# A change to a kernel

A Trainium2 kernel in Tile for eight cores. Each change is traced through the code before it is run; then its result is given, and at the end why.

## The inputs

From the reference program:

~~~python
D_MODEL = 1024
BATCH = 1
SEQ = 512
DEPTH = 1
M_HEADS = 4
M_V_WIDTH = 2 * D_MODEL
M_QK_WIDTH = D_MODEL
M_DV = M_V_WIDTH // M_HEADS
M_DK = M_QK_WIDTH // M_HEADS
M_CHUNK = 128
CONV_K = 4
A_HEADS = D_MODEL // 128
A_DH = 64
A_QK_WIDTH = A_HEADS * 2 * A_DH
A_V_WIDTH = A_HEADS * 2 * A_DH
Q_BLOCK = 128
REL_BUCKETS = 32
REL_MAX_DIST = 128
EPS = 1e-6
SPLITS = (M_QK_WIDTH, M_QK_WIDTH, M_V_WIDTH, M_V_WIDTH, M_V_WIDTH, M_HEADS, M_HEADS,
          A_QK_WIDTH, A_QK_WIDTH, A_V_WIDTH, A_V_WIDTH, D_MODEL, D_MODEL)
N_IN = 3 * M_QK_WIDTH - M_QK_WIDTH + 3 * M_V_WIDTH + 2 * M_HEADS + 2 * A_QK_WIDTH + 2 * A_V_WIDTH + 2 * D_MODEL
kernel_name = "hybrid_mlstm_diffattn_gated_block"
_drawn_inputs = setup_float32
def setup_float32(seed: int = 0) -> dict:
    key = jax.random.key(0)
    ks = jax.random.split(key, 24)
    nrm = jax.random.normal
    f32 = jnp.float32
    x = nrm(ks[0], (BATCH, SEQ, D_MODEL), f32)
    c = nrm(ks[1], (BATCH, D_MODEL), f32)
    norm_g = 1.0 + 0.05 * nrm(ks[2], (DEPTH, D_MODEL), f32)
    w_ada = 0.5 * D_MODEL ** -0.5 * nrm(ks[3], (DEPTH, D_MODEL, 3 * D_MODEL), f32)
    b_ada = 0.02 * nrm(ks[4], (DEPTH, 3 * D_MODEL), f32)
    w_in = D_MODEL ** -0.5 * nrm(ks[5], (DEPTH, D_MODEL, N_IN), f32)
    b_i = 0.1 * nrm(ks[6], (DEPTH, M_HEADS), f32)
    b_f = jnp.linspace(3.0, 6.0, M_HEADS, dtype=f32)[None] + 0.1 * nrm(ks[7], (DEPTH, M_HEADS), f32)
    b_if = jnp.concatenate([b_i, b_f], axis=-1)
    conv_w = CONV_K ** -0.5 * nrm(ks[8], (DEPTH, CONV_K, 2 * M_QK_WIDTH), f32)
    conv_b = 0.02 * nrm(ks[9], (DEPTH, 2 * M_QK_WIDTH), f32)
    mnorm_g = 1.0 + 0.05 * nrm(ks[10], (DEPTH, M_V_WIDTH), f32)
    w_proj_m = M_V_WIDTH ** -0.5 * nrm(ks[11], (DEPTH, M_V_WIDTH, D_MODEL), f32)
    lam_q1 = 0.1 * nrm(ks[12], (DEPTH, A_DH), f32)
    lam_k1 = 0.1 * nrm(ks[13], (DEPTH, A_DH), f32)
    lam_q2 = 0.1 * nrm(ks[14], (DEPTH, A_DH), f32)
    lam_k2 = 0.1 * nrm(ks[15], (DEPTH, A_DH), f32)
    anorm_g = 1.0 + 0.05 * nrm(ks[16], (DEPTH, A_V_WIDTH), f32)
    w_proj_a = A_V_WIDTH ** -0.5 * nrm(ks[17], (DEPTH, A_V_WIDTH, D_MODEL), f32)
    w_out = D_MODEL ** -0.5 * nrm(ks[18], (DEPTH, D_MODEL, D_MODEL), f32)
    rel_bias = 0.5 * nrm(ks[19], (REL_BUCKETS, A_HEADS), f32)
    final_g = 1.0 + 0.05 * nrm(ks[20], (D_MODEL,), f32)
    return {"x": x, "c": c, "norm_g": norm_g, "w_ada": w_ada, "b_ada": b_ada, "w_in": w_in,
            "b_if": b_if, "conv_w": conv_w, "conv_b": conv_b, "mnorm_g": mnorm_g, "w_proj_m": w_proj_m,
            "lam_q1": lam_q1, "lam_k1": lam_k1, "lam_q2": lam_q2, "lam_k2": lam_k2, "anorm_g": anorm_g,
            "w_proj_a": w_proj_a, "w_out": w_out, "rel_bias": rel_bias, "final_g": final_g}
def setup_float32(seed=0):
    import zlib
    import numpy as np
    out = dict(_drawn_inputs(seed))
    spreads = {}
    factors = {'norm_g': 5.159,
     'b_ada': 4.244,
     'conv_b': 186.133,
     'mnorm_g': 8.0,
     'lam_q1': 8.0,
     'lam_k1': 5.171,
     'lam_q2': 64.0,
     'lam_k2': 8.0,
     'anorm_g': 8.0,
     'rel_bias': 3.319}
    for name, (base, spread) in spreads.items():
        noise = np.random.default_rng([zlib.crc32(name.encode()), seed]).standard_normal(out[name].shape)
        drawn = base * np.exp(spread * noise) if base else spread * noise
        out[name] = __import__('jax').numpy.asarray(drawn.astype(out[name].dtype))
    for name, factor in factors.items():
        out[name] = (out[name] * factor).astype(out[name].dtype)
    return out
def setup_inputs():
    return {k: jnp.asarray(v).astype(jnp.bfloat16) for k, v in setup_float32(0).items()}
~~~

## The kernel

This version passes the check below.

~~~python
import math
import numpy as np
import concourse.bass as bass
from concourse import mybir
BF = mybir.dt.bfloat16
F32 = mybir.dt.float32
I32 = mybir.dt.int32
ALU = mybir.AluOpType
ACT = mybir.ActivationFunctionType
AX = mybir.AxisListType
GROUPS = [list(range(8))]
EPS = 1e-6
BIG = 1e30
ALL8 = ("core_a", "core_b", "hbm")
def input_shard_spec():
    return {
        "w_ada": (None, None, ALL8),
        "b_ada": (None, ALL8),
        "mnorm_g": (None, ALL8),
        "anorm_g": (None, ALL8),
        "rel_bias": (None, ALL8),
    }
def _t5_bucket(n):
    max_exact = 16
    nf = np.maximum(n, 1).astype(np.float32)
    large = max_exact + (
        np.log(nf / np.float32(max_exact)) / np.float32(math.log(128 / max_exact)) * np.float32(16)
    ).astype(np.int32)
    large = np.minimum(large, 31)
    return np.where(n < max_exact, n, large)
def _const_pack():
    import ml_dtypes
    r = np.arange(128)
    ident = (r[:, None] == r[None, :]).astype(np.float32)
    anti = (r[:, None] == 127 - r[None, :]).astype(np.float32)
    tri = (r[:, None] <= r[None, :]).astype(np.float32)
    sel = ((r[:, None] % 64) == (r[None, :] % 64)).astype(np.float32) / 1024.0
    mask = np.where(r[:, None] > r[None, :], BIG, 0.0).astype(np.float32)
    pack = np.concatenate([ident, sel, anti, tri, mask], axis=1).astype(ml_dtypes.bfloat16)
    m = np.arange(640)
    rel = 511 - m
    oh = np.zeros((33, 640), np.float32)
    buck = _t5_bucket(np.maximum(rel, 0))
    for i in range(640):
        if rel[i] >= 0:
            oh[buck[i], i] = 1.0
        else:
            oh[32, i] = 1.0
    return pack, oh.astype(ml_dtypes.bfloat16)
def kernel(tc, ins, outs):
    nc = tc.nc
    pack_np, oh_np = _const_pack()
    pack_d = nc.inline_tensor(pack_np, name="cpack")
    oh_d = nc.inline_tensor(oh_np, name="onehot")
    pid = nc.sync.partition_id()
    hd = pid // 2
    pidv = nc.vector.partition_id()
    hdv = pidv // 2
    from contextlib import ExitStack
    with ExitStack() as st:
        P = st.enter_context(tc.tile_pool(name="sb", bufs=1))
        R2 = st.enter_context(tc.tile_pool(name="rot", bufs=2))
        PS = st.enter_context(tc.tile_pool(name="ps", bufs=1, space=bass.MemoryType.PSUM))
        ET = mybir.EngineType
        st.enter_context(tc.manual_schedule(engines={ET.PE, ET.Activation, ET.DVE, ET.SP}))
        DR = st.enter_context(tc.tile_pool(name="dr", bufs=1, space=bass.MemoryType.DRAM))
        def sb(shape, dt, name, tag=None):
            return P.tile(shape, dt, name=name, **({"tag": tag} if tag else {}))
        def pa(name):
            return PS.tile([128, 512], F32, name=name, tag="a", bufs=4)
        def pb(name):
            return PS.tile([128, 512], F32, name=name, tag="b", bufs=4)
        def bfv(t, b):
            return t[:].bitcast(BF).rearrange("p (b c) -> p b c", b=b)
        V, S, G, T = nc.vector, nc.scalar, nc.gpsimd, nc.tensor
        cp = sb([128, 640], BF, "cp")
        S.dma_start(out=cp[:, 0:256], in_=pack_d[:, 0:256])
        ident = cp[:, 0:128]
        anti = cp[:, 256:384]
        maskb = cp[:, 512:640]
        prm = sb([32, 128], BF, "prm")
        S.dma_start(out=prm[0:8, :], in_=ins["c"][0].rearrange("(r p) -> r p", p=128))
        ohs = sb([33, 640], BF, "ohs")
        tabc = sb([33, 1], BF, "tabc")
        V.memset(tabc[:], -BIG)
        xs = sb([128, 512], BF, "xs")
        for h in range(2):
            nc.sync.dma_start(
                out=xs[64 * h : 64 * h + 64, :], in_=ins["x"][0][bass.ds(64 * pid, 64), 512 * h : 512 * h + 512]
            )
        ada = sb([128, 8, 384], BF, "ada", "r6")
        adv = ins["w_ada"][0].rearrange("(k p) n -> p k n", p=128)
        for q in range(4):
            nc.sync.dma_start(out=ada[:, 2 * q : 2 * q + 2, :], in_=adv[:, 2 * q : 2 * q + 2, :])
        S.dma_start(out=prm[8:16, :], in_=ins["norm_g"][0].rearrange("(r p) -> r p", p=128))
        S.dma_start(out=prm[16:19, :], in_=ins["b_ada"][0].rearrange("(r p) -> r p", p=128))
        xt = sb([128, 4, 1024], BF, "xt", "r8")
        xv = ins["x"][0].rearrange("(i p) n -> p i n", p=128)
        for i in range(4):
            nc.sync.dma_start(out=xt[:, i, :], in_=xv[:, i, :])
        warm = sb([128, 512], BF, "warm")
        V.memset(warm[:], 0.0)
        wt = sb([128, 1], F32, "wt")
        V.memset(wt[:], 0.0)
        S.activation(wt[:], wt[:], ACT.Exp)
        onesf = sb([128, 128], F32, "onesf")
        V.memset(onesf[:], 1.0)
        vext = sb([128, 4, 257], BF, "vext")
        V.memset(vext[:, :, 256:257], 1.0)
        raws = [sb([128, 515], BF, f"raw{f}") for f in range(4)]
        for f in range(4):
            V.memset(raws[f][:, 0:3], 0.0)
        zero4 = sb([128, 4], F32, "zero4")
        V.memset(zero4[:], 0.0)
        lfp = sb([128, 4], F32, "lfp")
        V.memset(lfp[:, 0:1], 0.0)
        self_ = sb([128, 128], F32, "self")
        V.tensor_copy(self_[:], cp[:, 128:256])
        def dummies(n, name):
            t = pb("warm" + name)
            for i in range(n):
                T.matmul(t[:], lhsT=warm[:, 0:128], rhs=warm[:], start=True, stop=True)
        def rsqrt(x, n, name, out=None):
            out = x if out is None else out
            y = R2.tile([128, n], F32, name="rq_y" + name, tag="rqy" + name)
            t = R2.tile([128, n], F32, name="rq_t" + name, tag="rqt" + name)
            xh = R2.tile([128, n], F32, name="rq_x" + name, tag="rqx" + name)
            V.tensor_single_scalar(y[:].bitcast(I32), x.bitcast(I32), 1, ALU.logical_shift_right)
            V.tensor_scalar(y[:].bitcast(I32), y[:].bitcast(I32), -1.0, 1597463007.0, ALU.mult, ALU.add)
            V.tensor_scalar_mul(xh[:], x, -0.5)
            for it in range(2):
                if n == 1:
                    V.tensor_scalar(t[:], y[:], y[:], xh[:], ALU.mult, ALU.mult)
                else:
                    V.tensor_mul(t[:], y[:], y[:])
                    V.tensor_mul(t[:], t[:], xh[:])
                V.scalar_tensor_tensor(out if it == 1 else y[:], t[:], 1.5, y[:], ALU.add, ALU.mult)
        def gather(out_ap, in_ap, stream, pattern, rearr=False):
            with tc.collective(replica_groups=GROUPS, shared_outs=[out_ap], sems=1, stream=stream) as cc:
                (recv,) = cc.sems
                kw = {"rearrange": pattern} if rearr else {"repeat": pattern}
                inc = cc.remote_dma_broadcast_einops(out_ap, in_ap, remote_sem=recv, **kw)
                cc.wait_inc(recv, inc, acquire=[out_ap])
        dummies(7, "0")
        p = pb("prmt")
        T.transpose(bfv(p, 1)[:, 0, 0:8], prm[0:8, :], ident[0:8, 0:8])
        cc0 = sb([128, 8], F32, "cc0")
        V.tensor_copy(cc0[:], bfv(p, 1)[:, 0, 0:8])
        th = sb([128, 8], F32, "cth")
        S.activation(th[:], cc0[:], ACT.Tanh, scale=0.5)
        ch = sb([128, 8], F32, "ch")
        V.tensor_scalar_mul(ch[:], cc0[:], 0.5)
        cact = sb([128, 8], F32, "cact")
        V.scalar_tensor_tensor(cact[:], th[:], 1.0, ch[:], ALU.add, ALU.mult)
        chl = sb([128, 8, 2], BF, "chl")
        V.tensor_copy(chl[:, :, 0], cact[:])
        V.tensor_sub(chl[:, :, 1], cact[:], chl[:, :, 0])
        j0 = R2.tile([128, 512], BF, name="jx0", tag="junk")
        xss = sb([128, 1], F32, "xss")
        S.activation(j0[:], xs[:], ACT.Square, accum_out=xss[:])
        dummies(2, "a")
        ssr = pb("ssr")
        T.matmul(ssr[:, 0:64], lhsT=xss[:].to_broadcast([128, 128]), rhs=self_[:, 0:64], start=True, stop=True)
        mpk = sb([128, 67], F32, "mpk")
        xr = sb([128, 64], F32, "xr")
        V.tensor_scalar_add(xr[:], ssr[:, 0:64], EPS)
        rsqrt(xr[:], 64, "x", mpk[:, 0:64])
        p = pb("modp")
        for q in range(4):
            for j in range(3):
                c0 = 8 * j + 2 * q
                for k in range(2 * q, 2 * q + 2):
                    T.matmul(
                        p[:, c0 : c0 + 2],
                        lhsT=ada[:, k, 128 * j : 128 * j + 128],
                        rhs=chl[:, k, :],
                        start=k == 2 * q,
                        stop=k == 2 * q + 1,
                    )
            if q < 3:
                dummies(1, f"m{q}")
        pp = pb("prmt2")
        T.transpose(bfv(pp, 1)[:, 0, 0:19], prm[0:19, :], ident[0:19, 0:19])
        pc = sb([128, 19], F32, "pc")
        V.tensor_copy(pc[:], bfv(pp, 1)[:, 0, 0:19])
        msum = sb([128, 3], F32, "msum")
        V.reduce_sum(msum[:], p[:, 0:24].rearrange("p (j q) -> p j q", j=3), axis=AX.X)
        V.tensor_add(mpk[:, 64:67], msum[:], pc[:, 16:19])
        modg = sb([128, 8, 67], F32, "modg")
        gather(modg[:], mpk[:], "mod", "R p f -> S p R f")
        rrep = modg[:, :, 0:64]
        wA = sb([128, 8, 1024], BF, "wA", "r16b")
        w_q, w_k, w_vg = wA[:, :, 0:256], wA[:, :, 256:512], wA[:, :, 512:904]
        V.tensor_copy(w_q[0:1, 0, 0:1], mpk[0:1, 64:65])
        xT = [pa(f"xT{i}") for i in range(4)]
        for i in range(4):
            for k in range(8):
                T.transpose(
                    bfv(xT[k // 2], 2)[:, k % 2, 128 * i : 128 * i + 128],
                    xt[:, i, 128 * k : 128 * k + 128],
                    ident,
                )
        dummies(3, "1")
        win = ins["w_in"][0].rearrange("(k p) n -> p k n", p=128)
        def wload(tile_ap, off, width, k0=0, k1=8):
            nc.sync.dma_start(out=tile_ap, in_=win[:, k0:k1, bass.ds(off, width)])
        for q in range(2):
            wload(w_q[:, 4 * q : 4 * q + 4, :], 256 * hd, 256, 4 * q, 4 * q + 4)
            wload(w_k[:, 4 * q : 4 * q + 4, :], 1024 + 256 * hd, 256, 4 * q, 4 * q + 4)
        nc.sync.dma_start(out=tabc[0:32, :], in_=ins["rel_bias"][:, :])
        nc.sync.dma_start(out=ohs[:], in_=oh_d[:, :])
        rrow = sb([1, 640], BF, "rrow")
        TT = sb([128, 512], BF, "TT")
        w_qa = sb([128, 8, 128], BF, "w_qa")
        wload(w_qa[:], 8200 + 128 * pid, 128)
        w_ka = sb([128, 8, 128], BF, "w_ka")
        wload(w_ka[:], 9224 + 128 * pid, 128)
        prm2 = sb([83, 128], BF, "prm2")
        nc.sync.dma_start(out=prm2[0:64, :], in_=ins["conv_w"][0].rearrange("t (r p) -> (t r) p", p=128))
        nc.sync.dma_start(out=prm2[64:80, :], in_=ins["conv_b"][0].rearrange("(r p) -> r p", p=128))
        nc.sync.dma_start(out=prm2[80:82, :], in_=ins["mnorm_g"][0].rearrange("(r p) -> r p", p=128))
        nc.sync.dma_start(out=prm2[82:83, :], in_=ins["anorm_g"][0].rearrange("(r p) -> r p", p=128))
        wload(w_vg[:, :, 0:256], 2048 + 256 * pid, 256)
        wload(w_vg[:, :, 256:384], 10248 + 128 * pid, 128)
        nc.sync.dma_start(out=w_vg[:, :, 384:392], in_=win[:, :, 8192:8200])
        bif = sb([128, 8], BF, "bif")
        nc.sync.dma_start(out=bif[:], in_=ins["b_if"][0].partition_broadcast(128))
        nc.sync.dma_start(out=cp[:, 256:640], in_=pack_d[:, 256:640])
        lams = sb([128, 4, 64], BF, "lams")
        for i, n in enumerate(("lam_q1", "lam_k1", "lam_q2", "lam_k2")):
            nc.sync.dma_start(out=lams[:, i, :], in_=ins[n][0].partition_broadcast(128))
        mod = sb([128, 24], F32, "mod")
        V.tensor_copy(mod[:].rearrange("p (r j) -> p r j", r=8), modg[:, :, 64:67])
        Acol = sb([128, 8], F32, "Acol")
        V.scalar_tensor_tensor(Acol[:], mod[:, 8:16], 1.0, pc[:, 8:16], ALU.add, ALU.mult)
        xrt = sb([128, 8, 512], F32, "xrt", "r16")
        hT = sb([128, 8, 512], BF, "hT")
        for k in range(8):
            V.tensor_mul(
                xrt[:, k, :].rearrange("p (r t) -> p r t", r=8),
                bfv(xT[k // 2], 2)[:, k % 2, :].rearrange("p (r t) -> p r t", r=8),
                rrep,
            )
            if k in (5, 7):
                V.tensor_scalar(
                    hT[:, k, :], xrt[:, k, :], Acol[:, k : k + 1], mod[:, k : k + 1], ALU.mult, ALU.add
                )
            else:
                S.activation(
                    hT[:, k, :], xrt[:, k, :], ACT.Identity, bias=mod[:, k : k + 1], scale=Acol[:, k : k + 1]
                )
        def proj_feat(w, c0, name):
            ps = pa(name)
            for k in range(8):
                T.matmul(ps[:], lhsT=w[:, k, c0 : c0 + 128], rhs=hT[:, k, :], start=k == 0, stop=k == 7)
            return ps
        def proj_tok(w, n, i, name):
            ps = pa(name)
            for k in range(8):
                T.matmul(
                    ps[:, 0:n],
                    lhsT=hT[:, k, 128 * i : 128 * i + 128],
                    rhs=w[:, k, 0:n],
                    start=k == 0,
                    stop=k == 7,
                )
            return ps
        pp = [pb(f"qk{f}") for f in range(4)]
        for k in range(8):
            for f in range(4):
                w = w_q if f < 2 else w_k
                c0 = 128 * (f % 2)
                T.matmul(pp[f][:], lhsT=w[:, k, c0 : c0 + 128], rhs=hT[:, k, :], start=k == 0, stop=k == 7)
        for f in range(4):
            (S.copy if f % 2 else V.tensor_copy)(raws[f][:, 3:515], pp[f][:])
        for c0 in (0, 320):
            p = pb("rp")
            T.matmul(p[0:1, 0:320], lhsT=tabc[:], rhs=ohs[:, c0 : c0 + 320], start=True, stop=True)
            S.copy(rrow[:, c0 : c0 + 320], p[0:1, 0:320])
        qaT = sb([128, 512], BF, "qaT")
        ps = proj_feat(w_qa, 0, "qa")
        S.mul(qaT[:], ps[:], 0.125)
        kaT = sb([128, 512], BF, "kaT")
        ps = proj_feat(w_ka, 0, "ka")
        S.copy(kaT[:], ps[:])
        p = pb("prm2t")
        T.transpose(bfv(p, 1)[:, 0, 0:83], prm2[:, :], ident[0:83, 0:83])
        p2 = sb([128, 83], F32, "p2")
        V.tensor_copy(p2[:], bfv(p, 1)[:, 0, 0:83])
        cw = sb([128, 4, 4], F32, "cw")
        cwv = p2[:, 0:64].rearrange("p (t r) -> p t r", t=4)
        V.tensor_scalar_mul(cw[:, :, 0:2], cwv[:, :, bass.ds(2 * hdv, 2)], 0.5)
        V.tensor_scalar_mul(cw[:, :, 2:4], cwv[:, :, bass.ds(2 * hdv + 8, 2)], 0.5)
        cb = sb([128, 4], F32, "cb")
        V.tensor_scalar_mul(cb[:, 0:2], p2[:, bass.ds(2 * hdv + 64, 2)], 0.5)
        V.tensor_scalar_mul(cb[:, 2:4], p2[:, bass.ds(2 * hdv + 72, 2)], 0.5)
        gcol = sb([128, 3], F32, "gcol")
        V.tensor_scalar_mul(gcol[:, 0:2], p2[:, 80:82], 0.5)
        V.tensor_scalar_mul(gcol[:, 2:3], p2[:, 82:83], 0.5 * 0.8)
        rra = rrow[:]
        nc.sync.dma_start(out=TT[:], in_=bass.AP(tensor=rra.tensor, offset=rra.offset, ap=[[640, 1], [1, 128], [1, 512]]))
        wG = sb([128, 8, 384], BF, "wG", "r6")
        wload(wG[:, :, 0:128], 11272 + 128 * pid, 128)
        w_o = sb([128, 8, 256], BF, "w_o")
        wload(w_o[:], 4096 + 256 * pid, 256)
        wload(wG[:, :, 128:256], 13320 + 128 * pid, 128)
        w_z = sb([128, 8, 256], BF, "w_z")
        wload(w_z[:], 6144 + 256 * pid, 256)
        wload(wG[:, :, 256:384], 12296 + 128 * pid, 128)
        w_pa = sb([128, 8, 1024], BF, "w_pa", "r16b")
        nc.sync.dma_start(out=w_pa[:], in_=ins["w_proj_a"][0].rearrange("(k p) n -> p k n", p=128))
        wpv = ins["w_proj_m"][0].rearrange("(r f p) n -> p f r n", f=2, p=128)
        w_pm = []
        for f in range(2):
            t = sb([128, 8, 1024], BF, f"w_pm{f}", "r16" if f == 0 else None)
            nc.sync.dma_start(out=t[:], in_=wpv[:, f])
            w_pm.append(t)
        w_out = sb([128, 8, 1024], BF, "w_out")
        nc.sync.dma_start(out=w_out[:], in_=ins["w_out"][0].rearrange("(k p) n -> p k n", p=128))
        fg = sb([128, 512], BF, "fg")
        for h in range(2):
            nc.sync.dma_start(
                out=fg[64 * h : 64 * h + 64, :],
                in_=ins["final_g"][512 * h : 512 * h + 512].partition_broadcast(64),
            )
        vas = sb([128, 4, 128], BF, "vas")
        gts = sb([128, 4, 8], F32, "gts")
        diag = sb([128, 4, 4, 128], BF, "diag", "r4")
        def vproj(i):
            ps = proj_tok(w_vg, 392, i, f"v{i}")
            V.tensor_add(gts[:, i, :], ps[:, 384:392], bif[:])
            S.copy(vext[:, i, 0:256], ps[:, 0:256])
            S.copy(vas[:, i, :], ps[:, 256:384])
            for j in range(4):
                V.tensor_scalar_mul(diag[:, i, j, :], ident, cw[:, j, i : i + 1])
        nm = sb([128, 4, 2], F32, "nm")
        ll = sb([128, 4, 2], F32, "ll")
        rl = sb([128, 4, 2], F32, "rl")
        aas, pts = {}, {}
        def logits(i):
            W = 128 * (i + 1)
            for m in range(2):
                ps = pb(f"L{i}{m}")
                T.matmul(ps[:, 0:W], lhsT=anti, rhs=TT[:, 384 - 128 * i : 512], start=True, stop=False)
                T.matmul(
                    ps[:, 0:W],
                    lhsT=qaT[64 * m : 64 * m + 64, 128 * i : 128 * i + 128],
                    rhs=kaT[64 * m : 64 * m + 64, 0:W],
                    start=False,
                    stop=True,
                )
                V.reduce_max(nm[:, i, m : m + 1], ps[:, 0:W], axis=AX.X, negate=True)
                pt = R2.tile([128, 512], BF, name=f"pt{m}", tag=f"pt{m}")
                S.activation(
                    pt[:, 0:W], ps[:, 0:W], ACT.Exp, bias=nm[:, i, m : m + 1], accum_out=ll[:, i, m : m + 1]
                )
                pts[i, m] = pt
        def combine(i):
            W = 128 * (i + 1)
            V.reciprocal(rl[:, i, :], ll[:, i, :])
            cc_ = R2.tile([128, 1], F32, name="cc_", tag="cc_")
            V.scalar_tensor_tensor(cc_[:], ll[:, i, 0:1], rl[:, i, 1:2], nlam[:], ALU.mult, ALU.mult)
            aa = sb([128, W], BF, f"aa{i}")
            V.scalar_tensor_tensor(aa[:], pts[i, 1][:, 0:W], cc_[:], pts[i, 0][:, 0:W], ALU.mult, ALU.add)
            aas[i] = aa
        aT = sb([128, 4, 4, 128], BF, "aT")
        def atrans(i):
            tp = pb(f"at{i}")
            for kb in range(i + 1):
                T.transpose(bfv(tp, 8)[:, kb, :], aas[i][:, 128 * kb : 128 * kb + 128], ident)
            S.copy(aT[:, i, 0 : i + 1, :], bfv(tp, 8)[:, 0 : i + 1, :])
        qk = []
        def conv(f):
            ps = pa(f"cv{f}")
            for j in range(4):
                T.matmul(ps[:], lhsT=diag[:, f, j, :], rhs=raws[f][:, j : j + 512], start=j == 0, stop=j == 3)
            tq = R2.tile([128, 512], BF, name="tq", tag="tq")
            S.activation(tq[:], ps[:], ACT.Tanh, bias=cb[:, f : f + 1])
            zq = R2.tile([128, 512], BF, name="zq", tag="zq")
            S.activation(zq[:], ps[:], ACT.Identity, bias=cb[:, f : f + 1])
            o = sb([128, 512], BF, f"qkc{f}")
            V.scalar_tensor_tensor(o[:], tq[:], 1.0, zq[:], ALU.add, ALU.mult)
            qk.append(o)
        nlam = sb([128, 1], F32, "nlam")
        lj = sb([128, 2, 64], F32, "lj")
        ls = sb([128, 2], F32, "ls")
        le = sb([128, 2], F32, "le")
        vproj(0)
        vproj(1)
        for i in range(2):
            V.tensor_mul(lj[:, i, :], lams[:, 2 * i, :], lams[:, 2 * i + 1, :])
        V.reduce_sum(ls[:], lj[:], axis=AX.X)
        S.activation(le[:], ls[:], ACT.Exp)
        V.scalar_tensor_tensor(nlam[:], le[:, 1:2], -(0.8 - 0.6), le[:, 0:1], ALU.add, ALU.subtract)
        logits(3)
        vproj(2)
        combine(3)
        logits(2)
        vproj(3)
        trif = sb([128, 128], F32, "trif")
        V.tensor_copy(trif[:], cp[:, 384:512])
        idf = sb([128, 128], F32, "idf")
        V.tensor_copy(idf[:], ident)
        fi = sb([128, 4], F32, "fi")
        V.tensor_copy(fi[:], gts[:, :, bass.ds(hdv + 4, 1)].rearrange("p a b -> p (a b)"))
        ii = sb([128, 4], F32, "ii")
        V.tensor_copy(ii[:], gts[:, :, bass.ds(hdv, 1)].rearrange("p a b -> p (a b)"))
        fa = sb([128, 4], F32, "fa")
        V.scalar_tensor_tensor(fa[:], fi[:], -1.0, fi[:], ALU.mult, ALU.min)
        fe = sb([128, 4], F32, "fe")
        S.activation(fe[:], fa[:], ACT.Exp)
        combine(2)
        f1 = sb([128, 4], F32, "f1")
        f2 = sb([128, 4], F32, "f2")
        fy = sb([128, 4], F32, "fy")
        V.tensor_scalar(f1[:], fe[:], 3.0, 6.0, ALU.mult, ALU.add)
        V.scalar_tensor_tensor(f2[:], fe[:], 6.0, fe[:], ALU.add, ALU.mult)
        V.tensor_mul(f1[:], f1[:], fe[:])
        V.tensor_scalar_add(f2[:], f2[:], 6.0)
        V.reciprocal(f2[:], f2[:])
        V.tensor_mul(fy[:], f1[:], f2[:])
        fx = sb([128, 4], F32, "fx")
        S.activation(fx[:], fy[:], ACT.Exp)
        conv(0)
        V.scalar_tensor_tensor(f2[:], fe[:], 1.0, fx[:], ALU.add, ALU.add)
        V.scalar_tensor_tensor(f1[:], fe[:], 1.0, fx[:], ALU.add, ALU.subtract)
        V.reciprocal(f2[:], f2[:])
        V.scalar_tensor_tensor(f1[:], f1[:], 2.0, f2[:], ALU.mult, ALU.mult)
        V.tensor_add(fy[:], fy[:], f1[:])
        lf = sb([128, 4], F32, "lf")
        V.scalar_tensor_tensor(lf[:], fi[:], 0.0, fy[:], ALU.min, ALU.subtract)
        V.tensor_tensor_scan(lfp[:, 1:4], lf[:, 0:3], zero4[:, 0:3], 0.0, ALU.add, ALU.add)
        logits(1)
        conv(1)
        p = pb("Fp")
        T.matmul(p[:, 0:4], lhsT=trif[:], rhs=lf[:], start=True, stop=False)
        T.matmul(p[:, 0:4], lhsT=onesf[:], rhs=lfp[:], start=False, stop=True)
        Fc = sb([128, 4], F32, "Fc")
        V.tensor_copy(Fc[:], p[:, 0:4])
        ac = sb([128, 4], F32, "ac")
        V.tensor_sub(ac[:], ii[:], Fc[:])
        combine(1)
        logits(0)
        conv(2)
        p = pb("arep")
        for i in range(4):
            T.matmul(
                p[:, 128 * i : 128 * i + 128],
                lhsT=ac[:, i : i + 1].to_broadcast([128, 128]),
                rhs=idf[:],
                start=True,
                stop=True,
            )
        asb = sb([128, 512], F32, "asb")
        S.copy(asb[:], p[:])
        combine(0)
        conv(3)
        M = sb([128, 512], F32, "M")
        V.tensor_tensor_scan(M[:], asb[:], asb[:], 0.0, ALU.max, ALU.max)
        Md = sb([128, 4, 128], F32, "Md")
        for i in range(4):
            V.tensor_add(Md[:, i, :], M[:, 128 * i : 128 * i + 128], maskb)
        for i in (3, 2, 1, 0):
            atrans(i)
        za = sb([128, 4, 128], BF, "za")
        ps = pa("za")
        for i in range(4):
            for k in range(8):
                T.matmul(
                    ps[:, 128 * i : 128 * i + 128],
                    lhsT=hT[:, k, 128 * i : 128 * i + 128],
                    rhs=wG[:, k, 0:128],
                    start=k == 0,
                    stop=k == 7,
                )
        tz = sb([128, 512], BF, "tza")
        S.activation(tz[:], ps[:], ACT.Tanh, scale=0.5)
        V.scalar_tensor_tensor(za[:].rearrange("p a b -> p (a b)"), tz[:], 1.0, ps[:], ALU.add, ALU.mult)
        ao = pb("ao")
        for i in range(4):
            for kb in range(i + 1):
                T.matmul(
                    ao[:, 128 * i : 128 * i + 128], lhsT=aT[:, i, kb, :], rhs=vas[:, kb, :], start=kb == 0, stop=kb == i
                )
        Pm = []
        def score(j):
            W = 512 - 128 * j
            E = R2.tile([128, 512], BF, name="E", tag="E")
            S.activation(E[:, 0:128], Md[:, j, :], ACT.Exp, bias=ac[:, j : j + 1], scale=-1.0)
            if W > 128:
                S.activation(E[:, 128:W], M[:, 128 * (j + 1) : 512], ACT.Exp, bias=ac[:, j : j + 1], scale=-1.0)
            ps = pa(f"S{j}")
            for kk in range(2):
                T.matmul(
                    ps[:, 0:W],
                    lhsT=qk[2 + kk][:, 128 * j : 128 * j + 128],
                    rhs=qk[kk][:, 128 * j : 512],
                    start=kk == 0,
                    stop=kk == 1,
                )
            o = sb([128, W], BF, f"P{j}")
            V.scalar_tensor_tensor(o[:], ps[:, 0:W], 1.0 / 16, E[:, 0:W], ALU.mult, ALU.mult)
            Pm.append(o)
        to = sb([128, 4, 256], BF, "to")
        def oproj(i):
            ps = proj_tok(w_o, 256, i, f"o{i}")
            S.activation(to[:, i, :], ps[:, 0:256], ACT.Tanh, scale=0.5)
        hr = [sb([128, 8, 64], BF, f"hr{f}") for f in range(3)]
        hown = [sb([128, 8, 64], BF, f"hown{f}") for f in range(3)]
        def share(f, src, dst, name):
            gather(dst[:], src[:], name, "R P S F -> S P R F", rearr=True)
        score(0)
        oss = sb([128, 4], F32, "oss")
        for i in range(4):
            jk = R2.tile([128, 128], BF, name="jk2", tag="junk")
            S.activation(jk[:], ao[:, 128 * i : 128 * i + 128], ACT.Square, accum_out=oss[:, i : i + 1])
        oproj(0)
        score(1)
        r1 = rl[:, :, 0]
        r2 = sb([128, 4], F32, "r2")
        V.tensor_mul(r2[:], r1, r1)
        V.scalar_tensor_tensor(r2[:], oss[:], 1.0 / 128, r2[:], ALU.mult, ALU.mult)
        V.tensor_scalar_add(r2[:], r2[:], EPS)
        rsqrt(r2[:], 4, "s")
        V.tensor_mul(r2[:], r2[:], r1)
        wa = sb([128, 4, 128], BF, "wa")
        for i in range(4):
            V.scalar_tensor_tensor(
                wa[:, i, :], ao[:, 128 * i : 128 * i + 128], r2[:, i : i + 1], za[:, i, :], ALU.mult, ALU.mult
            )
        oproj(1)
        score(2)
        oproj(2)
        score(3)
        tp = pb("hat")
        for i in range(4):
            T.transpose(bfv(tp, 8)[:, i, :], wa[:, i, :], ident)
        S.mul(hown[2][:].rearrange("p r t -> p (r t)"), tp[:].bitcast(BF)[:, 0:512], gcol[:, 2:3])
        share(2, hown[2], hr[2], "h2")
        oproj(3)
        p = pb("mcol")
        for i in range(4):
            T.matmul(p[:, i : i + 1], lhsT=M[0:1, 128 * i : 128 * i + 128], rhs=onesf[0:1, 0:1], start=True, stop=True)
        mc = sb([128, 4], F32, "mc")
        V.tensor_add(mc[:], p[:, 0:4], Fc[:])
        em = sb([128, 4], F32, "em")
        S.activation(em[:], mc[:], ACT.Exp, scale=-1.0)
        up = sb([128, 4, 256], BF, "up")
        uss = sb([128, 4], F32, "uss")
        dn = sb([128, 4], F32, "dn")
        for i in range(4):
            ps = pa(f"n{i}")
            for j in range(i + 1):
                T.matmul(
                    ps[:, 0:257],
                    lhsT=Pm[j][:, 128 * (i - j) : 128 * (i - j) + 128],
                    rhs=vext[:, j, :],
                    start=j == 0,
                    stop=j == i,
                )
            V.scalar_tensor_tensor(up[:, i, :], to[:, i, :], 1.0, ps[:, 0:256], ALU.add, ALU.mult)
            V.tensor_scalar(dn[:, i : i + 1], ps[:, 256:257], -1.0, em[:, i : i + 1], ALU.mult, ALU.max)
            V.tensor_max(dn[:, i : i + 1], dn[:, i : i + 1], ps[:, 256:257])
            jk = R2.tile([128, 256], BF, name="jk", tag="junk")
            S.activation(jk[:], up[:, i, :], ACT.Square, accum_out=uss[:, i : i + 1])
        ssg = sb([128, 8, 4], F32, "ssg")
        gather(ssg[:], uss[:], "ss", "R p f -> S p R f")
        rden = sb([128, 4], F32, "rden")
        V.reciprocal(rden[:], dn[:])
        rd2 = sb([128, 4], F32, "rd2")
        V.tensor_mul(rd2[:], rden[:], rden[:])
        tgr = [sb([128, 8, 64], BF, f"tgr{n}") for n in "am"]
        def gate(n, c0):
            ps = proj_feat(wG, c0, "g" + "am"[n])
            t = sb([128, 8, 64], BF, "tg" + "am"[n])
            S.activation(t[:].rearrange("p r t -> p (r t)"), ps[:], ACT.Tanh, scale=0.5)
            share(0, t, tgr[n], "g" + "am"[n])
        tgt = [sb([128, 512], BF, f"tgt{n}") for n in "am"]
        def gate_rows(n):
            tp = pb("gt" + "am"[n])
            for h in range(2):
                for j in range(4):
                    T.transpose(
                        tp[:].bitcast(BF)[64 * h : 64 * h + 64, 128 * j : 128 * j + 128],
                        tgr[n][:, 4 * h + j, :],
                        ident,
                    )
            S.copy(tgt[n][:], tp[:].bitcast(BF)[:, 0:512])
        zs = sb([128, 4, 256], BF, "zs")
        def zproj(i):
            ps = proj_tok(w_z, 256, i, f"z{i}")
            tz = R2.tile([128, 256], BF, name="tz", tag="tz")
            S.activation(tz[:], ps[:, 0:256], ACT.Tanh, scale=0.5)
            V.scalar_tensor_tensor(zs[:, i, :], tz[:], 1.0, ps[:, 0:256], ALU.add, ALU.mult)
        gate(0, 128)
        for i in range(4):
            zproj(i)
        sst = sb([128, 4], F32, "sst")
        V.tensor_add(
            sst[:],
            ssg[:, bass.ds(2 * hdv, 1), :].rearrange("p a b -> p (a b)"),
            ssg[:, bass.ds(2 * hdv + 1, 1), :].rearrange("p a b -> p (a b)"),
        )
        sc = sb([128, 4], F32, "sc")
        V.scalar_tensor_tensor(sc[:], sst[:], 1.0 / 512, rd2[:], ALU.mult, ALU.mult)
        V.tensor_scalar_add(sc[:], sc[:], 4 * EPS)
        rsqrt(sc[:], 4, "s")
        V.tensor_mul(sc[:], sc[:], rden[:])
        wm = sb([128, 4, 256], BF, "wm")
        for i in range(4):
            V.scalar_tensor_tensor(wm[:, i, :], up[:, i, :], sc[:, i : i + 1], zs[:, i, :], ALU.mult, ALU.mult)
        gate(1, 256)
        gate_rows(0)
        for f in range(2):
            tp = pb(f"hmt{f}")
            for i in range(4):
                T.transpose(bfv(tp, 8)[:, i, :], wm[:, i, 128 * f : 128 * f + 128], ident)
            S.mul(hown[f][:].rearrange("p r t -> p (r t)"), tp[:].bitcast(BF)[:, 0:512], gcol[:, f : f + 1])
            share(f, hown[f], hr[f], f"h{f}")
        gb = sb([128, 8], BF, "gb")
        V.tensor_scalar_mul(gb[:], mod[:, 16:24], 0.5)
        grep = sb([128, 512], F32, "grep")
        p = pb("grp")
        for h in range(2):
            for j in range(4):
                T.matmul(
                    p[64 * h : 64 * h + 64, 128 * j : 128 * j + 128],
                    lhsT=gb[:, 4 * h + j : 4 * h + j + 1].to_broadcast([128, 64]),
                    rhs=ident,
                    start=True,
                    stop=True,
                )
        S.copy(grep[:], p[:])
        def tok_mm(ps, lhs, w, start, stop):
            for r in range(8):
                for h in range(2):
                    T.matmul(
                        ps[64 * h : 64 * h + 64, :],
                        lhsT=lhs(r),
                        rhs=w[:, r, 512 * h : 512 * h + 512],
                        start=start and r == 0,
                        stop=stop and r == 7,
                        skip_group_check=True,
                    )
        psa = pa("psa")
        tok_mm(psa, lambda r: hr[2][:, r, :], w_pa, True, True)
        y12 = sb([128, 2, 512], F32, "y12", "r4")
        V.scalar_tensor_tensor(y12[:, 0, :], tgt[0][:], 1.0, psa[:], ALU.add, ALU.mult)
        gate_rows(1)
        psm = pa("psm")
        for f in range(2):
            tok_mm(psm, lambda r: hr[f][:, r, :], w_pm[f], f == 0, f == 1)
        yb = sb([128, 512], BF, "yb")
        yT = sb([128, 4, 128], BF, "yT")
        tp = pb("yTp")
        for c in range(2):
            sl = slice(256 * c, 256 * c + 256)
            V.scalar_tensor_tensor(y12[:, 1, sl], tgt[1][:, sl], 1.0, psm[:, sl], ALU.add, ALU.mult)
            V.tensor_add(yb[:, sl], y12[:, 0, sl], y12[:, 1, sl])
            for j in (2 * c, 2 * c + 1):
                T.transpose(bfv(tp, 8)[:, j, :], yb[:, 128 * j : 128 * j + 128], ident)
            S.copy(yT[:, 2 * c : 2 * c + 2, :], bfv(tp, 8)[:, 2 * c : 2 * c + 2, :])
        ops = pa("ops")
        for n, r in enumerate((0, 1, 4, 5, 2, 3, 6, 7)):
            for h in range(2):
                T.matmul(
                    ops[64 * h : 64 * h + 64, :],
                    lhsT=yT[:, r % 4, 64 * (r // 4) : 64 * (r // 4) + 64],
                    rhs=w_out[:, r, 512 * h : 512 * h + 512],
                    start=n == 0,
                    stop=n == 7,
                    skip_group_check=True,
                )
        of = sb([128, 512], F32, "of")
        V.tensor_mul(of[:], ops[:], grep[:])
        V.tensor_add(of[:], of[:], xs[:])
        jk = R2.tile([128, 512], BF, name="jk3", tag="junk")
        fss = sb([128, 1], F32, "fss")
        S.activation(jk[:], of[:], ACT.Square, accum_out=fss[:])
        p = pb("fssp")
        T.matmul(p[:, 0:1], lhsT=self_[:], rhs=fss[:], start=True, stop=True)
        fr = sb([128, 1], F32, "fr")
        V.tensor_scalar_add(fr[:], p[:, 0:1], EPS)
        rsqrt(fr[:], 1, "f")
        oo = sb([128, 512], BF, "oo")
        V.scalar_tensor_tensor(oo[:], of[:], fr[:], fg[:], ALU.mult, ALU.mult)
        ogt = sb([128, 4, 1024], BF, "og", "r8")
        og = ogt[:].rearrange("p a (b n) -> p (a b) n", b=2)
        gather(og, oo[:], "out", "R p f -> S p R f")
        ov = outs[0][0].rearrange("(r t) n -> t r n", t=64)
        for h in range(2):
            nc.sync.dma_start(out=ov[:, :, 512 * h : 512 * h + 512], in_=og[64 * h : 64 * h + 64, :, :])
~~~

## The check

Each version is built for the chip and then run in the instruction-level simulator with its race detector on. The run must end, and the outputs must be finite and agree with the reference within bounds. A version can fail by a data race, a semaphore race, a deadlock, NaN or inf, wrong values, a read of memory that it has not written, or a refusal by the build. The simulator fills memory that was never written with NaN and refuses most reads of bytes that still belong to an earlier tile. Tile gives a tile its slot at its first write; tiles of one tag take their slots in the order in which the code first writes them, while other ready work may be reordered; a deadlock over slots is found when the kernel is built.

## Change 1, to the kernel above

~~~diff
--- before.py
+++ after.py
@@ -207,14 +207,6 @@
         for q in range(2):
             wload(w_q[:, 4 * q : 4 * q + 4, :], 256 * hd, 256, 4 * q, 4 * q + 4)
             wload(w_k[:, 4 * q : 4 * q + 4, :], 1024 + 256 * hd, 256, 4 * q, 4 * q + 4)
-        nc.sync.dma_start(out=tabc[0:32, :], in_=ins["rel_bias"][:, :])
-        nc.sync.dma_start(out=ohs[:], in_=oh_d[:, :])
-        rrow = sb([1, 640], BF, "rrow")
-        TT = sb([128, 512], BF, "TT")
-        w_qa = sb([128, 8, 128], BF, "w_qa")
-        wload(w_qa[:], 8200 + 128 * pid, 128)
-        w_ka = sb([128, 8, 128], BF, "w_ka")
-        wload(w_ka[:], 9224 + 128 * pid, 128)
         prm2 = sb([83, 128], BF, "prm2")
         nc.sync.dma_start(out=prm2[0:64, :], in_=ins["conv_w"][0].rearrange("t (r p) -> (t r) p", p=128))
         nc.sync.dma_start(out=prm2[64:80, :], in_=ins["conv_b"][0].rearrange("(r p) -> r p", p=128))
@@ -226,6 +218,14 @@
         bif = sb([128, 8], BF, "bif")
         nc.sync.dma_start(out=bif[:], in_=ins["b_if"][0].partition_broadcast(128))
         nc.sync.dma_start(out=cp[:, 256:640], in_=pack_d[:, 256:640])
+        nc.sync.dma_start(out=tabc[0:32, :], in_=ins["rel_bias"][:, :])
+        nc.sync.dma_start(out=ohs[:], in_=oh_d[:, :])
+        rrow = sb([1, 640], BF, "rrow")
+        TT = sb([128, 512], BF, "TT")
+        w_qa = sb([128, 8, 128], BF, "w_qa")
+        wload(w_qa[:], 8200 + 128 * pid, 128)
+        w_ka = sb([128, 8, 128], BF, "w_ka")
+        wload(w_ka[:], 9224 + 128 * pid, 128)
         lams = sb([128, 4, 64], BF, "lams")
         for i, n in enumerate(("lam_q1", "lam_k1", "lam_q2", "lam_k2")):
             nc.sync.dma_start(out=lams[:, i, :], in_=ins[n][0].partition_broadcast(128))
@@ -273,16 +273,6 @@
                 T.matmul(pp[f][:], lhsT=w[:, k, c0 : c0 + 128], rhs=hT[:, k, :], start=k == 0, stop=k == 7)
         for f in range(4):
             (S.copy if f % 2 else V.tensor_copy)(raws[f][:, 3:515], pp[f][:])
-        for c0 in (0, 320):
-            p = pb("rp")
-            T.matmul(p[0:1, 0:320], lhsT=tabc[:], rhs=ohs[:, c0 : c0 + 320], start=True, stop=True)
-            S.copy(rrow[:, c0 : c0 + 320], p[0:1, 0:320])
-        qaT = sb([128, 512], BF, "qaT")
-        ps = proj_feat(w_qa, 0, "qa")
-        S.mul(qaT[:], ps[:], 0.125)
-        kaT = sb([128, 512], BF, "kaT")
-        ps = proj_feat(w_ka, 0, "ka")
-        S.copy(kaT[:], ps[:])
         p = pb("prm2t")
         T.transpose(bfv(p, 1)[:, 0, 0:83], prm2[:, :], ident[0:83, 0:83])
         p2 = sb([128, 83], F32, "p2")
@@ -297,32 +287,6 @@
         gcol = sb([128, 3], F32, "gcol")
         V.tensor_scalar_mul(gcol[:, 0:2], p2[:, 80:82], 0.5)
         V.tensor_scalar_mul(gcol[:, 2:3], p2[:, 82:83], 0.5 * 0.8)
-        rra = rrow[:]
-        nc.sync.dma_start(out=TT[:], in_=bass.AP(tensor=rra.tensor, offset=rra.offset, ap=[[640, 1], [1, 128], [1, 512]]))
-        wG = sb([128, 8, 384], BF, "wG", "r6")
-        wload(wG[:, :, 0:128], 11272 + 128 * pid, 128)
-        w_o = sb([128, 8, 256], BF, "w_o")
-        wload(w_o[:], 4096 + 256 * pid, 256)
-        wload(wG[:, :, 128:256], 13320 + 128 * pid, 128)
-        w_z = sb([128, 8, 256], BF, "w_z")
-        wload(w_z[:], 6144 + 256 * pid, 256)
-        wload(wG[:, :, 256:384], 12296 + 128 * pid, 128)
-        w_pa = sb([128, 8, 1024], BF, "w_pa", "r16b")
-        nc.sync.dma_start(out=w_pa[:], in_=ins["w_proj_a"][0].rearrange("(k p) n -> p k n", p=128))
-        wpv = ins["w_proj_m"][0].rearrange("(r f p) n -> p f r n", f=2, p=128)
-        w_pm = []
-        for f in range(2):
-            t = sb([128, 8, 1024], BF, f"w_pm{f}", "r16" if f == 0 else None)
-            nc.sync.dma_start(out=t[:], in_=wpv[:, f])
-            w_pm.append(t)
-        w_out = sb([128, 8, 1024], BF, "w_out")
-        nc.sync.dma_start(out=w_out[:], in_=ins["w_out"][0].rearrange("(k p) n -> p k n", p=128))
-        fg = sb([128, 512], BF, "fg")
-        for h in range(2):
-            nc.sync.dma_start(
-                out=fg[64 * h : 64 * h + 64, :],
-                in_=ins["final_g"][512 * h : 512 * h + 512].partition_broadcast(64),
-            )
         vas = sb([128, 4, 128], BF, "vas")
         gts = sb([128, 4, 8], F32, "gts")
         diag = sb([128, 4, 4, 128], BF, "diag", "r4")
@@ -331,8 +295,6 @@
             V.tensor_add(gts[:, i, :], ps[:, 384:392], bif[:])
             S.copy(vext[:, i, 0:256], ps[:, 0:256])
             S.copy(vas[:, i, :], ps[:, 256:384])
-            for j in range(4):
-                V.tensor_scalar_mul(diag[:, i, j, :], ident, cw[:, j, i : i + 1])
         nm = sb([128, 4, 2], F32, "nm")
         ll = sb([128, 4, 2], F32, "ll")
         rl = sb([128, 4, 2], F32, "rl")
@@ -385,22 +347,14 @@
         lj = sb([128, 2, 64], F32, "lj")
         ls = sb([128, 2], F32, "ls")
         le = sb([128, 2], F32, "le")
-        vproj(0)
-        vproj(1)
-        for i in range(2):
-            V.tensor_mul(lj[:, i, :], lams[:, 2 * i, :], lams[:, 2 * i + 1, :])
-        V.reduce_sum(ls[:], lj[:], axis=AX.X)
-        S.activation(le[:], ls[:], ACT.Exp)
-        V.scalar_tensor_tensor(nlam[:], le[:, 1:2], -(0.8 - 0.6), le[:, 0:1], ALU.add, ALU.subtract)
-        logits(3)
-        vproj(2)
-        combine(3)
-        logits(2)
-        vproj(3)
         trif = sb([128, 128], F32, "trif")
         V.tensor_copy(trif[:], cp[:, 384:512])
         idf = sb([128, 128], F32, "idf")
         V.tensor_copy(idf[:], ident)
+        for i in range(4):
+            vproj(i)
+            for j in range(4):
+                V.tensor_scalar_mul(diag[:, i, j, :], ident, cw[:, j, i : i + 1])
         fi = sb([128, 4], F32, "fi")
         V.tensor_copy(fi[:], gts[:, :, bass.ds(hdv + 4, 1)].rearrange("p a b -> p (a b)"))
         ii = sb([128, 4], F32, "ii")
@@ -409,7 +363,9 @@
         V.scalar_tensor_tensor(fa[:], fi[:], -1.0, fi[:], ALU.mult, ALU.min)
         fe = sb([128, 4], F32, "fe")
         S.activation(fe[:], fa[:], ACT.Exp)
-        combine(2)
+        for i in range(2):
+            V.tensor_mul(lj[:, i, :], lams[:, 2 * i, :], lams[:, 2 * i + 1, :])
+        V.reduce_sum(ls[:], lj[:], axis=AX.X)
         f1 = sb([128, 4], F32, "f1")
         f2 = sb([128, 4], F32, "f2")
         fy = sb([128, 4], F32, "fy")
@@ -421,7 +377,7 @@
         V.tensor_mul(fy[:], f1[:], f2[:])
         fx = sb([128, 4], F32, "fx")
         S.activation(fx[:], fy[:], ACT.Exp)
-        conv(0)
+        S.activation(le[:], ls[:], ACT.Exp)
         V.scalar_tensor_tensor(f2[:], fe[:], 1.0, fx[:], ALU.add, ALU.add)
         V.scalar_tensor_tensor(f1[:], fe[:], 1.0, fx[:], ALU.add, ALU.subtract)
         V.reciprocal(f2[:], f2[:])
@@ -430,8 +386,44 @@
         lf = sb([128, 4], F32, "lf")
         V.scalar_tensor_tensor(lf[:], fi[:], 0.0, fy[:], ALU.min, ALU.subtract)
         V.tensor_tensor_scan(lfp[:, 1:4], lf[:, 0:3], zero4[:, 0:3], 0.0, ALU.add, ALU.add)
-        logits(1)
-        conv(1)
+        V.scalar_tensor_tensor(nlam[:], le[:, 1:2], -(0.8 - 0.6), le[:, 0:1], ALU.add, ALU.subtract)
+        for c0 in (0, 320):
+            p = pb("rp")
+            T.matmul(p[0:1, 0:320], lhsT=tabc[:], rhs=ohs[:, c0 : c0 + 320], start=True, stop=True)
+            S.copy(rrow[:, c0 : c0 + 320], p[0:1, 0:320])
+        rra = rrow[:]
+        nc.sync.dma_start(out=TT[:], in_=bass.AP(tensor=rra.tensor, offset=rra.offset, ap=[[640, 1], [1, 128], [1, 512]]))
+        wG = sb([128, 8, 384], BF, "wG", "r6")
+        wload(wG[:, :, 0:128], 11272 + 128 * pid, 128)
+        w_o = sb([128, 8, 256], BF, "w_o")
+        wload(w_o[:], 4096 + 256 * pid, 256)
+        wload(wG[:, :, 128:256], 13320 + 128 * pid, 128)
+        w_z = sb([128, 8, 256], BF, "w_z")
+        wload(w_z[:], 6144 + 256 * pid, 256)
+        wload(wG[:, :, 256:384], 12296 + 128 * pid, 128)
+        w_pa = sb([128, 8, 1024], BF, "w_pa", "r16b")
+        nc.sync.dma_start(out=w_pa[:], in_=ins["w_proj_a"][0].rearrange("(k p) n -> p k n", p=128))
+        wpv = ins["w_proj_m"][0].rearrange("(r f p) n -> p f r n", f=2, p=128)
+        w_pm = []
+        for f in range(2):
+            t = sb([128, 8, 1024], BF, f"w_pm{f}", "r16" if f == 0 else None)
+            nc.sync.dma_start(out=t[:], in_=wpv[:, f])
+            w_pm.append(t)
+        w_out = sb([128, 8, 1024], BF, "w_out")
+        nc.sync.dma_start(out=w_out[:], in_=ins["w_out"][0].rearrange("(k p) n -> p k n", p=128))
+        fg = sb([128, 512], BF, "fg")
+        for h in range(2):
+            nc.sync.dma_start(
+                out=fg[64 * h : 64 * h + 64, :],
+                in_=ins["final_g"][512 * h : 512 * h + 512].partition_broadcast(64),
+            )
+        qaT = sb([128, 512], BF, "qaT")
+        ps = proj_feat(w_qa, 0, "qa")
+        S.mul(qaT[:], ps[:], 0.125)
+        kaT = sb([128, 512], BF, "kaT")
+        ps = proj_feat(w_ka, 0, "ka")
+        S.copy(kaT[:], ps[:])
+        conv(0)
         p = pb("Fp")
         T.matmul(p[:, 0:4], lhsT=trif[:], rhs=lf[:], start=True, stop=False)
         T.matmul(p[:, 0:4], lhsT=onesf[:], rhs=lfp[:], start=False, stop=True)
@@ -439,9 +431,8 @@
         V.tensor_copy(Fc[:], p[:, 0:4])
         ac = sb([128, 4], F32, "ac")
         V.tensor_sub(ac[:], ii[:], Fc[:])
-        combine(1)
-        logits(0)
-        conv(2)
+        logits(3)
+        conv(1)
         p = pb("arep")
         for i in range(4):
             T.matmul(
@@ -453,15 +444,22 @@
             )
         asb = sb([128, 512], F32, "asb")
         S.copy(asb[:], p[:])
-        combine(0)
-        conv(3)
+        combine(3)
+        logits(2)
+        conv(2)
         M = sb([128, 512], F32, "M")
         V.tensor_tensor_scan(M[:], asb[:], asb[:], 0.0, ALU.max, ALU.max)
         Md = sb([128, 4, 128], F32, "Md")
         for i in range(4):
-            V.tensor_add(Md[:, i, :], M[:, 128 * i : 128 * i + 128], maskb)
-        for i in (3, 2, 1, 0):
-            atrans(i)
+            G.tensor_add(Md[:, i, :], M[:, 128 * i : 128 * i + 128], maskb)
+        combine(2)
+        logits(1)
+        conv(3)
+        combine(1)
+        logits(0)
+        atrans(3)
+        atrans(2)
+        combine(0)
         za = sb([128, 4, 128], BF, "za")
         ps = pa("za")
         for i in range(4):
@@ -476,6 +474,8 @@
         tz = sb([128, 512], BF, "tza")
         S.activation(tz[:], ps[:], ACT.Tanh, scale=0.5)
         V.scalar_tensor_tensor(za[:].rearrange("p a b -> p (a b)"), tz[:], 1.0, ps[:], ALU.add, ALU.mult)
+        atrans(1)
+        atrans(0)
         ao = pb("ao")
         for i in range(4):
             for kb in range(i + 1):
@@ -532,12 +532,12 @@
         score(2)
         oproj(2)
         score(3)
+        oproj(3)
         tp = pb("hat")
         for i in range(4):
             T.transpose(bfv(tp, 8)[:, i, :], wa[:, i, :], ident)
         S.mul(hown[2][:].rearrange("p r t -> p (r t)"), tp[:].bitcast(BF)[:, 0:512], gcol[:, 2:3])
         share(2, hown[2], hr[2], "h2")
-        oproj(3)
         p = pb("mcol")
         for i in range(4):
             T.matmul(p[:, i : i + 1], lhsT=M[0:1, 128 * i : 128 * i + 128], rhs=onesf[0:1, 0:1], start=True, stop=True)
~~~

### Trace

**1. Hunks in order.**
- SP loads: `tabc`, `ohs`, `w_qa`, `w_ka` move behind the `prm2`, `w_vg`, `bif` and `cp[:, 256:640]` loads. `rrow` and `TT` are declared later.
- The `rp` matmuls (tag "b") and the `qa`, `ka` projections (tag "a") leave their place after the `raws` copies.
- The `TT` DMA and the loads of `wG` (r6), `w_o`, `w_z`, `w_pa` (r16b), `w_pm` (r16), `w_out`, `fg` leave their place.
- `vproj` loses its `diag` loop; the loop returns at the call site.
- `trif`, `idf` come before the four `vproj` calls.
- The lambda arithmetic is spread among the gate arithmetic.
- The `rp` block, `TT` DMA, weight loads, `qa`/`ka` and `conv(0)` now follow the forget-gate chain.
- `logits`, `combine`, `conv`, `atrans` interleave differently, and `Md` is added by `G.tensor_add`.
- `oproj(3)` precedes `hat`.

**2. SP order and the bias row.** Does anything SP waits for at `TT` depend on a later SP load? `manual_schedule(engines={ET.PE, ET.Activation, ET.DVE, ET.SP})` names SP, so its code order matters. `TT` reads `rrow`, written by `S.copy(rrow[:, c0 : c0 + 320], ...)` for c0 = 0 and 320. Those copies read `rp`, made from `tabc` and `ohs`, both loaded ahead of `TT`.

On PE, ahead of `rp` stand the q/k projections, `prm2t` and four `vproj`. They need `w_q`, `w_k`, `prm2`, `w_vg`, `hT`, all loaded or produced earlier. On ACT the work ahead is the `raws` copies, the `vext`/`vas` copies and the Exps of `fa`, `fy`, `ls`. The last reads `lams`, also loaded before `TT`. No link points back to a load behind `TT`.

The overlapping read covers 127 + 511 = 638, inside 640.

**3. Tags that reuse slots.** r16b: `wA` is read last by `vproj(3)`, which now precedes the `w_pa` DMA in code; its earlier readers are the q/k matmuls. SP then waits for PE work that needs nothing behind it. r6: `ada` was read last by `modp`, long before `wG`. r16: `xrt` was read last by the `hT` pass on ACT and DVE. r4: `diag` is read by `conv(3)` before `y12` is first written. First writes per tag keep their order: `wA` then `w_pa`, `ada` then `wG`, `xrt` then `w_pm0`, `diag` then `y12`.

**4. PSUM tag "b", four slots.** Sequence: `qk0..3`, `prm2t`, `rp`, `rp`, `Fp`, `L30`, `L31`, `arep`, `L20`, `L21`, `L10`, `L11`, `L00`, `L01`, `at3`, `at2`, `at1`, `at0`, `ao`, `hat`, `mcol`.

First reuse: `prm2t` takes a `qk` slot whose reader is the `raws` copy, ahead in code. A middle one: `arep` follows `rp`, `Fp`, `L30`, `L31`; it waits for the second or an earlier `rp` to be read, and each read stands earlier. `at3` needs a slot from the `L` tiles, whose last readers are `reduce_max` and Exp inside `logits`. DVE's reduce for `logits(0)` stands behind `combine(1)`, which needs only `pts` and `ll` of block 1.

`ao` stays live until `wa`; between come no "b" tiles, and `hat` and `mcol` find three other slots. No tile waits for a reader placed after a later tile on the same in-order engine.

**5. PSUM tag "a".** `v0..v3` follow `xT0..3`, which DVE read in the `hT` pass. Then `qa`, `ka`, `cv0`, `cv1`, `cv2`, `cv3`, `za`, `S0`, `o0`, `S1`, `o1`, `S2`, `o2`, `S3`, `o3`, `n0`. `o3` now comes directly after `S3`, as its call does; its reader is the Tanh on ACT, and `S3` is read by the `P3` product. `n0` reuses the slot of `o2` or older. Each reader stands before the reusing writer.

**6. Are the gate values complete when read?** `fi` reads `gts[:, :, ...]` for all four i. The loop `for i in range(4): vproj(i)` precedes it. `diag` reads `cw[:, j, i : i + 1]`, written in the `p2` block, which still precedes. For i = 0, j = 0 the four columns of `cw` are filled; for i = 3 the same, from the `2:4` half.

`trif` reads `cp[:, 384:512]`; the load `cp[:, 256:640]` is still ahead of it in code. `anti` and `maskb` lie in the same load.

**7. The lambda chain across ACT and DVE.** DVE: `lj`, `ls`, then `f1`, `f2`, `fy`. ACT: `fe`, `fx`, `le`. DVE then uses `fx`, and `nlam` uses `le`. `fx` waits for `fy` and `le` for `ls`; both precede on DVE anything that waits for `fx`. `nlam` is written before `combine(3)`, its first reader. This closes by the printed order.

**8. Attention blocks.** `pt0`, `pt1` have two buffers each. Order: logits 3, combine 3, logits 2, combine 2, logits 1, combine 1, logits 0, combine 0. At most one pair is live unread. `atrans(3)` needs `aas[3]`, from `combine(3)`; `atrans(2)` follows `combine(2)`; `atrans(1)` and `atrans(0)` stand after `za`, behind `combine(1)` and `combine(0)`. The dictionary keys exist at each call. `ao` follows all four; for i = 3 it reads `aT[:, 3, 0..3]`, all copied by `S.copy(aT[:, i, 0 : i + 1, :], ...)`.

`qk` is appended by conv 0, 1, 2, 3 in that order, so `qk[2 + kk]` in `score` still names the keys. `tq` and `zq` are consumed within each `conv`.

**9. The new Pool add.** `G.tensor_add(Md[:, i, :], M[:, 128 * i : ...], maskb)`: is each operand legal? `M` and `Md` are float32 in SBUF and `maskb` is bfloat16 in SBUF, so the PSUM ban for GPSIMD, stated on the Trainium skill's GPSIMD page, is not touched. Shapes are [128, 128] three times. The add is the ordinary fp32 elementwise path; 1e30 in bfloat16 plus a finite value stays finite, and Exp with scale -1 gives 0.

The GPSIMD page warns that consecutive Pool instructions are no barrier between cores. The four adds write disjoint column blocks and read no Pool output, so no core reads another's bytes.

Ordering with DVE's scan and ACT's Exp comes from the tracked dependencies on `M` and `Md`. DVE may be held by the shared port as the SBUF page describes, which costs time only.

**10. Could Pool's order deadlock?** Pool is not in the manual set, so ready work is placed on it. Which parts of the collectives in `gather` run on Pool is not printed. `Md` needs `M`, which needs `asb` and `arep`; none waits for a gather after "mod". The "h2" send needs `hown[2]`, whose transposes stand behind `score(3)`; the adds become ready earlier. No cycle appears.

**11. The moved `oproj(3)`.** It writes `to[:, 3, :]`, read in the `n3` step later. `w_o` was loaded on SP long before. ACT runs its Tanh before `S.mul(hown[2])`, with no dependence between them.

**12. Weighing.** No new tile appears, so space does not grow. The riskiest new access is Pool's `Md` add, closed by SBUF-only operands and the tracked dependence to `score`. The next is `TT`, closed by `rrow` being written ahead of it from loads earlier on SP. The forecast is a pass, with leftover doubt on Pool placement and mixed dtypes there.

Verdict before the run: it passes the check (chance of passing: 88 in 100).

### Result

The version passed the check.

## Why change 1 passed

A near version read memory that it had not written, or went out of bounds:

~~~text
concourse.bass_interp.WorkerFailure: Worker process crashed during simulation: 1 (exit code 1), 2 (exit code 1), 3 (exit code 1), 4 (exit code 1), 5 (exit code 1), 6 (exit code 1), 7 (exit code 1), 8 (exit code 1)
Worker 1 raised RuntimeError: Attempt to read data for sbuf tensor rrow_303 (id: 42) accessed memory that's uninitialized
(The other workers' errors are in this exception's `raised`, and on stderr.)
~~~

From that version to this one:

~~~diff
--- before.py
+++ after.py
@@ -288,30 +288,4 @@
         V.tensor_scalar_mul(gcol[:, 0:2], p2[:, 80:82], 0.5)
         V.tensor_scalar_mul(gcol[:, 2:3], p2[:, 82:83], 0.5 * 0.8)
-        rra = rrow[:]
-        nc.sync.dma_start(out=TT[:], in_=bass.AP(tensor=rra.tensor, offset=rra.offset, ap=[[640, 1], [1, 128], [1, 512]]))
-        wG = sb([128, 8, 384], BF, "wG", "r6")
-        wload(wG[:, :, 0:128], 11272 + 128 * pid, 128)
-        w_o = sb([128, 8, 256], BF, "w_o")
-        wload(w_o[:], 4096 + 256 * pid, 256)
-        wload(wG[:, :, 128:256], 13320 + 128 * pid, 128)
-        w_z = sb([128, 8, 256], BF, "w_z")
-        wload(w_z[:], 6144 + 256 * pid, 256)
-        wload(wG[:, :, 256:384], 12296 + 128 * pid, 128)
-        w_pa = sb([128, 8, 1024], BF, "w_pa", "r16b")
-        nc.sync.dma_start(out=w_pa[:], in_=ins["w_proj_a"][0].rearrange("(k p) n -> p k n", p=128))
-        wpv = ins["w_proj_m"][0].rearrange("(r f p) n -> p f r n", f=2, p=128)
-        w_pm = []
-        for f in range(2):
-            t = sb([128, 8, 1024], BF, f"w_pm{f}", "r16" if f == 0 else None)
-            nc.sync.dma_start(out=t[:], in_=wpv[:, f])
-            w_pm.append(t)
-        w_out = sb([128, 8, 1024], BF, "w_out")
-        nc.sync.dma_start(out=w_out[:], in_=ins["w_out"][0].rearrange("(k p) n -> p k n", p=128))
-        fg = sb([128, 512], BF, "fg")
-        for h in range(2):
-            nc.sync.dma_start(
-                out=fg[64 * h : 64 * h + 64, :],
-                in_=ins["final_g"][512 * h : 512 * h + 512].partition_broadcast(64),
-            )
         vas = sb([128, 4, 128], BF, "vas")
         gts = sb([128, 4, 8], F32, "gts")
@@ -418,4 +392,30 @@
             T.matmul(p[0:1, 0:320], lhsT=tabc[:], rhs=ohs[:, c0 : c0 + 320], start=True, stop=True)
             S.copy(rrow[:, c0 : c0 + 320], p[0:1, 0:320])
+        rra = rrow[:]
+        nc.sync.dma_start(out=TT[:], in_=bass.AP(tensor=rra.tensor, offset=rra.offset, ap=[[640, 1], [1, 128], [1, 512]]))
+        wG = sb([128, 8, 384], BF, "wG", "r6")
+        wload(wG[:, :, 0:128], 11272 + 128 * pid, 128)
+        w_o = sb([128, 8, 256], BF, "w_o")
+        wload(w_o[:], 4096 + 256 * pid, 256)
+        wload(wG[:, :, 128:256], 13320 + 128 * pid, 128)
+        w_z = sb([128, 8, 256], BF, "w_z")
+        wload(w_z[:], 6144 + 256 * pid, 256)
+        wload(wG[:, :, 256:384], 12296 + 128 * pid, 128)
+        w_pa = sb([128, 8, 1024], BF, "w_pa", "r16b")
+        nc.sync.dma_start(out=w_pa[:], in_=ins["w_proj_a"][0].rearrange("(k p) n -> p k n", p=128))
+        wpv = ins["w_proj_m"][0].rearrange("(r f p) n -> p f r n", f=2, p=128)
+        w_pm = []
+        for f in range(2):
+            t = sb([128, 8, 1024], BF, f"w_pm{f}", "r16" if f == 0 else None)
+            nc.sync.dma_start(out=t[:], in_=wpv[:, f])
+            w_pm.append(t)
+        w_out = sb([128, 8, 1024], BF, "w_out")
+        nc.sync.dma_start(out=w_out[:], in_=ins["w_out"][0].rearrange("(k p) n -> p k n", p=128))
+        fg = sb([128, 512], BF, "fg")
+        for h in range(2):
+            nc.sync.dma_start(
+                out=fg[64 * h : 64 * h + 64, :],
+                in_=ins["final_g"][512 * h : 512 * h + 512].partition_broadcast(64),
+            )
         qaT = sb([128, 512], BF, "qaT")
         ps = proj_feat(w_qa, 0, "qa")
~~~

The easiest place to break was the `TT` load. It reads `rrow` through a hand-built pattern, `ap=[[640, 1], [1, 128], [1, 512]]`, whose last element is 127 + 511 = 638, inside 640. Only `S.copy(rrow[:, c0 : c0 + 320], p[0:1, 0:320])`, for `c0` 0 and 320, writes that row.

Change 1 moves those copies far down, behind the gate arithmetic. Tile takes its dependencies from the traced order of accesses: a read waits only for writes already traced. So the `TT` DMA has to move with the copies, and here it stands just after them.

In the near version the DMA and the weight loads stayed above `vas`, while the copies stood below, so no write of `rrow` preceded the read. Its message names `rrow_303` as uninitialized; the moved lines account for that. The message does not name the reading instruction, but this DMA is the only reader of `rrow` in the code.

The DMA now waits for ACT, which waits for the two `rp` matmuls. Their inputs `tabc` and `ohs` are loaded earlier on SP, and so is what the work ahead of those matmuls and copies on PE and ACT needs, so SP waits for nothing queued behind it. The weight loads moved along behind `TT`, and their readers all come later in the code.

On a chip. No chip run of this version is shown, and a pass in the simulator leaves that open.

The trace in hindsight. The forecast was right. Step 2 decided it: it tied `TT` to the two `rrow` copies and traced their inputs to loads ahead on SP. One side remark there is false: of the Exp of `ls` it says "The last reads `lams`". That activation reads `ls`; `lams` is read by the two DVE `V.tensor_mul` calls into `lj`. The conclusion stands, as `lams` is loaded before `TT` either way. Step 4 says that `combine(1)` "needs only `pts` and `ll` of block 1"; it also reads `nlam`, which DVE writes well before, so its conclusion holds too.

Step 12 ranked the Pool `Md` add above `TT`, yet the near version failed at `rrow`. Step 10's "so ready work is placed on it" guesses at the scheduler. The pass settles, for the build and simulator, the doubts over mixed dtypes and Pool placement.

To carry over. When a change moves the instructions that write a buffer further down a Tile kernel, check that each reader, here a DMA with a hand-built pattern, still comes after them in the code, and that the inputs of those writers are loaded ahead of that DMA on its queue.
